# A change to a kernel

A Trainium2 kernel in Tile. Each change is traced through the code before it is run; then its result is given, and at the end why.

## The inputs

From the reference program:

~~~python
D_MODEL = 1024
BATCH = 1
SEQ = 256
DEPTH = 2
HEAD_DIM = 64
RET_DIM = D_MODEL // 4
RET_HEADS = RET_DIM // HEAD_DIM
RET_CHUNK = 128
SSD_DIM = D_MODEL // 2
SSD_HEADS = SSD_DIM // HEAD_DIM
SSD_GROUPS = 2
SSD_STATE = 64
SSD_CONV = 4
SSD_CHUNK = 128
SSD_CONV_DIM = SSD_DIM + 2 * SSD_GROUPS * SSD_STATE
SWA_DIM = D_MODEL // 4
SWA_HEADS = SWA_DIM // HEAD_DIM
SWA_KV_HEADS = 2
SWA_KV_DIM = SWA_KV_HEADS * HEAD_DIM
WINDOW = 128
REL_BUCKETS = 32
REL_MAX_DIST = WINDOW
MIX_DIM = RET_DIM + SSD_DIM + SWA_DIM
IN_SIZES = (RET_DIM, RET_DIM, RET_DIM, RET_DIM,
            SSD_DIM, SSD_CONV_DIM, SSD_HEADS,
            SWA_DIM, SWA_KV_DIM, SWA_KV_DIM)
IN_DIM = sum(IN_SIZES)
D_FF = 2816
N_EXPERTS = 8
TOP_K = 2
D_FF_EXPERT = 3584
N_DENSE = (DEPTH + 1) // 2
N_MOE = DEPTH // 2
DEEPNORM_ALPHA = (2 * DEPTH) ** 0.25
DEEPNORM_BETA = (8 * DEPTH) ** -0.25
LN_EPS = 1e-5
kernel_name = 'hybrid_ret_ssd_swa_moe_deepnorm_adaln'
~~~

The reference program's inputs, by name, type and shape:

~~~text
x: float32 [1, 256, 1024]
c: float32 [1, 1024]
positions: int32 [1, 256]
rel_bias: float32 [32, 4]
w_ada: float32 [2, 1024, 6144]
b_ada: float32 [2, 6144]
w_in: float32 [2, 1024, 2824]
w_out: float32 [2, 1024, 1024]
conv_w: float32 [2, 4, 768]
conv_b: float32 [2, 768]
dt_bias: float32 [2, 8]
a_log: float32 [2, 8]
d_skip: float32 [2, 8]
ssd_norm_w: float32 [2, 512]
sinks: float32 [2, 4]
ln_g: float32 [2, 2, 1024]
ln_b: float32 [2, 2, 1024]
ffn_w_gate: float32 [1, 1024, 2816]
ffn_w_up: float32 [1, 1024, 2816]
ffn_w_down: float32 [1, 2816, 1024]
router_w: float32 [1, 1024, 8]
router_b: float32 [1, 8]
expert_w_gate: float32 [1, 8, 1024, 3584]
expert_w_up: float32 [1, 8, 1024, 3584]
expert_w_down: float32 [1, 8, 3584, 1024]
~~~

## The kernel

This version passes the check below. Parts that the changes do not touch are left out, as marked.

~~~python
import itertools
import math
from collections import deque
from contextlib import ExitStack, contextmanager
import numpy as np
import concourse.bass as bass
import concourse.tile as tile
from concourse import mybir
from concourse._compat import with_exitstack
F32 = mybir.dt.float32
F32R = mybir.dt.float32r
I32 = mybir.dt.int32
# ... lines 13 to 16 left out
P = 128
D = 1024
NK = 8
T = 256
N_EXP = 8
FF_STEPS = 11
EX_STEPS = 7
ALPHA = 4.0 ** 0.25
EPS = 1e-5
NEG = -1e30
ORDERED = {mybir.EngineType.PE, mybir.EngineType.DVE, mybir.EngineType.Activation}
W_HALVES = 5
# ... lines 29 to 37 left out
N_BIG = 4
FIRST_AHEAD = False
ORDER = 28 * "BS"
SMALL = 64
PAIR_AT = (2, 4, 9, 25)
# ... lines 43 to 50 left out
    off, at = {}, 0
# ... lines 52 to 61 left out
def _constants():
# ... lines 63 to 65 left out
    parts["ident"] = np.eye(P, dtype=f)
# ... lines 67 to 79 left out
    own = np.where(i[None, :] <= i[:, None], 0.0, NEG).astype(f)
    prev = np.where(i[None, :] > i[:, None], 0.0, NEG).astype(f)
    parts["swamask"] = np.concatenate([prev, own], 1)
    parts["iota"] = np.broadcast_to(i.astype(f)[None], (P, P))
    parts["iota64"] = np.broadcast_to((i % 64).astype(f)[None], (P, P))
    parts["first"] = np.broadcast_to(np.where(np.arange(8) == 0, 1e6 if FIRST_AHEAD else 0.0, -np.arange(8.0)).astype(f)[None], (P, 8))
# ... lines 86 to 90 left out
    mixer = {k: parts.pop(k) for k in ("decayT", "dq", "swamask")}
# ... lines 92 to 127 left out
def _layout(a):
# ... lines 129 to 131 left out
    rows = []
    for l in range(2):
        rows += [a["b_ada"][l][2048:3072], a["b_ada"][l][5120:6144]]
        rows += [a["ln_g"][l, 0], a["ln_b"][l, 0], a["ln_g"][l, 1], a["ln_b"][l, 1]]
    out["rows"] = np.ascontiguousarray(np.stack(rows))
# ... lines 137 to 142 left out
    for l in range(2):
        w = a["w_in"][l]
        aq = w[:, C_AQ:C_AK].reshape(D, 2, 2, 64).transpose(0, 2, 1, 3).reshape(D, 256)
        cm.append(_kblocks(np.concatenate([w[:, C_XBC:C_DT], aq], 1), 4, 512))
        ak.append(_kblocks(w[:, C_AK:C_AV], 8, 128)[0, 0])
        tm.append(_kblocks(w[:, 0:1024], 4, 512))
        zw = np.concatenate([w[:, C_Z:C_XBC], w[:, C_DT:C_AQ], w[:, C_AV:]], 1)
        zz.append(_kblocks(zw, 4, 324))
# ... lines 151 to 156 left out
    ex = np.empty((N_EXP, EX_STEPS, 6, P, 2048), np.float32)
    for e in range(N_EXP):
        ex[e, :, 0:2] = _kblocks(a["expert_w_gate"][0, e], 4, 512)
        ex[e, :, 2:4] = _kblocks(a["expert_w_up"][0, e], 4, 512)
        ex[e, :, 4:6] = _kblocks(a["expert_w_down"][0, e], 2, 1024)[0].reshape(EX_STEPS, 2, P, 2048)
    out["wexp"] = ex.reshape(N_EXP * EX_STEPS * 6, P, 2048)
    return out, (coff, moff), poff
@with_exitstack
def block_stack_kernel(ctx: ExitStack, tc: tile.TileContext, I, out, coff, poff, cap=P):
    nc = tc.nc
    MULT, ADD, SUB, MAX = ALU.mult, ALU.add, ALU.subtract, ALU.max
    keep = ctx.enter_context(tc.tile_pool(name="keep", bufs=1))
    ring = ctx.enter_context(tc.tile_pool(name="ring", bufs=4))
    wpool = ctx.enter_context(tc.tile_pool(name="wsplit", bufs=W_HALVES))
    work = ctx.enter_context(tc.tile_pool(name="work", bufs=2))
# ... lines 172 to 174 left out
    psC = ctx.enter_context(tc.tile_pool(name="psC", bufs=1, space=bass.MemoryType.PSUM))
    def bankA():
        return psA.tile([P, 512], F32, tag="A", name="A")
    def bankB():
        return psB.tile([P, 512], F32, tag="B", name="B")
    def bankC():
        return psC.tile([P, 512], F32, tag="C", name="C")
# ... lines 182 to 186 left out
    mixc = work.tile([P, 2048], F32, tag="mixc", name="mixc", bufs=1)
# ... lines 188 to 196 left out
    ident, mle, mgt = C("ident"), C("mle"), C("mgt")
    crep = W("crep").rearrange("p (k m) -> p k m", k=NK)
    def slab(tag, name):
        return work.tile([P, 2048], F32, tag=tag, name=name, bufs=1)
    def tokens(tag, name):
        return slab(tag, name).rearrange("p (t d) -> p t d", t=2)
    x_tok = tokens("xa", "x_tok")
    xT = slab("xb", "xT").rearrange("p (k t) -> p k t", k=NK)
    raws = deque([lambda: ring.tile([P, 2048], F32, tag="raw", name="raw")] * 4)
    wpools = deque([wpool] * W_HALVES)
    last = {}
    def more_w(name, n=2):
        scope = tc.tile_pool(name=name, bufs=n)
        pool = scope.__enter__()
        wpools.extend([pool] * n)
        return pool, scope
    def less_w(pool, scope=None):
        while pool in wpools:
            wpools.remove(pool)
        if scope is not None:
# ... lines 217 to 225 stand in the diff
        return raw
    class Halves:
        def __init__(self, tiles, m):
            self.tiles, self.m = tiles, m
        def __getitem__(self, at):
            s = at[1]
            i = s.start // self.m
            return self.tiles[i][:, s.start - i * self.m:s.stop - i * self.m]
    def split(src, n=2048, cuts=1):
        return split_raw(load(src, n), n, cuts)
    def split_half(pool, raw, i, n=2048, cuts=1, eng=nc.vector):
        w = pool.tile([P, 2, 1024], F32R, tag="raw", name="w")
# ... lines 238 to 240 left out
        for at in range(0, h, m):
            s, r = slice(at, at + m), raw[:, h * i + at:h * i + at + m]
# ... lines 243 to 245 left out
    def split_raw(raw, n=2048, cuts=1):
        ws = []
        for i in range(2):
            ws.append(split_half(wpools[0], raw, i, n, cuts))
            wpools.rotate(-1)
        return [Halves(w, n // 2) for w in zip(*ws)]
    class Feed:
# ... lines 253 to 255 left out
        def fill(self, n):
            while True:
                if not self.half:
                    if not self.items or (kind := self.items[0][0]) == "r" and self.n["r"] >= BLOCKS_AHEAD \
                            or kind == "w" and self.n["w"] >= n:
                        return
                    src, pieces = self.items.popleft()[1:]
                    raw = load(src(), pieces=pieces)
                    if kind == "r":
                        self.ready.append((kind, raw))
                        self.n["r"] += 1
                    else:
                        self.half.extend([(raw, 0), (raw, 1)])
                elif self.n["w"] < n:
                    self.ready.append(("w", split_half(wpool, *self.half.popleft())))
                    self.n["w"] += 1
                else:
                    return
        def take(self):
            self.fill(W_HALVES)
# ... lines 276 to 278 left out
    def mm3(ps, a1, a2, b1, b2, start, stop, **kw):
        nc.tensor.matmul(ps, lhsT=a1, rhs=b1, start=start, stop=False, **kw)
        nc.tensor.matmul(ps, lhsT=a1, rhs=b2, start=False, stop=False, **kw)
        last["mm"] = nc.tensor.matmul(ps, lhsT=a2, rhs=b1, start=False, stop=stop, **kw)
    modc = [keep.tile([P, 48], F32, name=f"modc{l}") for l in range(2)]
    def ada_load(l, b):
        raw = ada_pool.tile([P, 2048], F32, tag="ada", name="ada")
        nc.sync.dma_start(out=raw, in_=I["wada"][l, b])
        return raw
    def ada_sum(l, b, bank):
        raw = ada_load(l, b).rearrange("p (k n) -> p k n", k=NK)
        part = ada_pool.tile([P, 256], F32, tag="part", name="part")
        nc.vector.tensor_scalar(part, raw[:, 0, :], crep[:, 0, 0:1], None, op0=MULT)
        for k in range(1, NK):
            nc.vector.scalar_tensor_tensor(part, raw[:, k, :], crep[:, k, 0:1], part, op0=MULT, op1=ADD)
        return bank(), part, C("one")
    def ada_part(l, b, bank, raw=None):
        raw = (ada_load(l, b) if raw is None else raw).rearrange("p (k n) -> p k n", k=NK)
        ps = bank()
        for r in range(2):
            for q in range(4):
                k = 4 * r + q
                nc.tensor.matmul(ps[32 * q:32 * q + 32, 0:256], lhsT=crep[:, k, :], rhs=raw[:, k, :],
                                 start=(r == 0), stop=(r == 1))
        part = ada_pool.tile([P, 256], F32, tag="part", name="part")
        nc.scalar.copy(part, ps[:, 0:256])
# ... lines 305 to 313 left out
    def ada_cols(l, b, on_dve=False):
        ada_emit(l, b, *(ada_sum if on_dve else ada_part)(l, b, bankC))
    def row_load(g, i):
        nc.sync.dma_start(out=g, in_=I["rows"][i:i + 1, :].to_broadcast([P, D]))
        return g
    def gate_tile(part_i):
        if part_i == 0:
            last["pair"] = tokens("pair", "ga")
            return last["pair"][:, 0, :]
        return work.tile([P, D], F32, tag="row", name="gf", bufs=1)
    def ada_rows(l, part_i):
        g = row_load(gate_tile(part_i), 6 * l + part_i)
        for j in range(4):
            ps, part, sel = ada_part(l, (8 if part_i == 0 else 20) + j, bankC)
            nc.tensor.matmul(ps[:, 256:512], lhsT=sel.to_broadcast([P, P]), rhs=part, start=True, stop=True)
            s = slice(256 * j, 256 * j + 256)
            nc.vector.scalar_tensor_tensor(g[:, s], ps[:, 256:512], 1.0, g[:, s], op0=ADD, op1=ADD)
        return g
    def row_products(cols, j, ps):
        for c in range(4):
            nc.tensor.matmul(ps[:, c * P:(c + 1) * P], lhsT=cols[:, 4 * j + c:4 * j + c + 1].to_broadcast([P, P]),
                             rhs=ident, start=True, stop=True)
    def row_evacuate(g, j, ps, scale=1.0):
        nc.scalar.activation(g[:, 512 * j:512 * j + 512], ps, AF.Copy, scale=scale)
    def row_half(g, cols, j, scale=1.0):
        ps = bankC()
        row_products(cols, j, ps)
        row_evacuate(g, j, ps, scale)
# ... lines 342 to 348 left out
    h1 = work.tile([P, NK, T], F32R, tag="h1", name="h1", bufs=1)
    h2 = work.tile([P, NK, T], F32R, tag="h2", name="h2", bufs=1)
    def make_ht(hp, t, R, ac):
        ts = slice(t * P, t * P + P)
        for k4, ht in enumerate(h_rows(hp, t, R, ac)):
            ks = slice(4 * k4, 4 * k4 + 4)
            ia = nc.scalar.copy(h1[:, ks, ts], ht)
            iv = nc.vector.tensor_tensor(h2[:, ks, ts], ht, h1[:, ks, ts].bitcast(F32), op=SUB)
        tail[:] = [ia, iv]
    def h_rows(hp, t, R, ac):
        hts = []
        for k4 in range(2):
            ps = bankB().rearrange("p (c n) -> p c n", c=4)
            for c in range(4):
                k = 4 * k4 + c
                nc.tensor.transpose(ps[:, c, :], R[:, t, k * P:(k + 1) * P], ident)
            ht = hp(k4) if callable(hp) else hp.tile([P, 4, P], F32, tag="h32", name="h32", bufs=4)
            for c in range(4):
                k = 4 * k4 + c
                sc, sh = ac[:, 0, k:k + 1], ac[:, 1, k:k + 1]
                if k4 == 0 or t == 0:
                    nc.scalar.activation(ht[:, c, :], ps[:, c, :], AF.Identity, scale=sc, bias=sh)
                else:
                    nc.vector.tensor_scalar(ht[:, c, :], ps[:, c, :], sc, sh, op0=MULT, op1=ADD)
            hts.append(ht)
# ... lines 374 to 376 left out
    def behind(*what):
        with ExitStack() as st:
            for ins in what or tail:
                st.enter_context(tc.issue_after(ins.ins))
            yield
    def make_h(hp, k, src, sc, sh):
        nc.scalar.activation(h1[:, k, :], src, AF.Identity, scale=sc, bias=sh)
        t = hp.tile([P, T], F32, tag="h32", name="h32", bufs=2)
        nc.vector.tensor_scalar(t, src, sc, sh, op0=MULT, op1=ADD)
# ... lines 386 to 410 left out
    def bias_table():
        scr = dram.tile([4, P, P], F32, name="relscr")
        ps = bankB().rearrange("p (h m) -> p h m", h=4)
# ... lines 414 to 416 left out
        rr = work.tile([P, 4, P], F32, tag="row", name="rr", bufs=1)
# ... lines 418 to 428 left out
    def norm_stats(t, acc, g, xold, R):
        st = work.tile([P, 2, 6], F32, tag="st", name="st")
        for j in range(2):
            s = slice(512 * j, 512 * j + 512)
            nc.vector.tensor_tensor(R[:, t, s], acc[j], g[:, s], op=MULT)
            nc.vector.scalar_tensor_tensor(R[:, t, s], xold[:, t, s], ALPHA, R[:, t, s], op0=MULT, op1=ADD)
            nc.vector.bn_stats(st[:, j, :], R[:, t, s])
        return row_scale(st)
    def row_scale(st):
        ag = work.tile([P, 2], F32, tag="ag", name="ag")
        nc.vector.bn_aggr(ag, st.rearrange("p a b -> p (a b)"))
        rs = work.tile([P, 3], F32, tag="rs", name="rs")
        nc.vector.tensor_scalar(rs[:, 1:2], ag[:, 1:2], EPS, None, op0=ADD)
        nc.vector.tensor_scalar(rs[:, 2:3], ag[:, 0:1], -1.0, None, op0=MULT)
        rsqrt(rs[:, 0:1], rs[:, 1:2])
        nc.gpsimd.tensor_tensor(rs[:, 1:2], rs[:, 2:3], rs[:, 0:1], op=MULT)
        return rs
    def norm_scale(t, R, rs):
        for j in range(2):
            s = slice(512 * j, 512 * j + 512)
            nc.scalar.activation(R[:, t, s], R[:, t, s], AF.Identity, scale=rs[:, 0:1], bias=rs[:, 1:2])
    def next_h(hp, g, xold, R, cols, ahead):
        def follow(t, acc):
            rs = norm_stats(t, acc, g, xold, R)
            if t == 0:
                norm_scale(0, R, rs)
            else:
                ac = cols()
# ... lines 457 to 465 left out
    def affine_rows(R, l, j):
        rows = tokens("pair", "gb")
# ... lines 468 to 470 left out
    def affine_cols(l, j, lm, base):
        ac = work.tile([P, 2, NK], F32, tag="ac", name="ac")
# ... lines 473 to 477 left out
    def tm_products(ps, w, kh, tiles, n, part=(0, 4), ends=(0, NK - 1)):
# ... lines 479 to 486 left out
    def cm_products(ps, w, kh, part=(0, 4)):
# ... lines 488 to 492 left out
    def mixers(l, fill, zw, quads):
        with tc.tile_pool(name=f"mix{l}", bufs=2) as mp:
            def t1(name, shape):
                return mp.tile(shape, F32, tag="t1", name=name, bufs=6)
            def t2(name, shape=None):
                return mp.tile(shape or [P, 512], F32, tag="t2", name=name, bufs=13)
            def t4(name, shape):
                return mp.tile(shape, F32, tag="t4", name=name, bufs=4)
# ... lines 501 to 536 left out
            def convolve(quad, pairs):
                for i in pairs:
                    ps = quad[i % 2]
                    v = t2("cv", [P, 2, T])
                    for c in range(2):
                        ch = 2 * i + c
                        nc.scalar.activation(v[:, c, :], ps[:, c, :], AF.Identity, scale=cw[:, ch, 3:4],
                                             bias=W(f"cb{l}")[:, ch:ch + 1])
# ... lines 545 to 650 left out
            def rotate():
# ... lines 652 to 655 left out
                for t in range(2):
                    src = ra[t].rearrange("p (h a d) -> p h a d", h=8, a=2)
# ... lines 658 to 727 left out
            def retain():
# ... lines 729 to 753 left out
                gs = mp.tile([P, 4, 8], F32, tag="gs", name="gs", bufs=1)
# ... lines 755 to 766 left out
            def attend():
                nonlocal yw
                pw = bankC()
                for t, lg, nb in ((0, lg0, 1), (1, lg1, 2)):
                    pt = t2("pT", [P, 4, P]) if t == 0 else t4("pT", [P, 8, P])
# ... lines 772 to 812 left out
            def small_mix(y, k0):
                yt = y.rearrange("p (t h) d -> p t (h d)", t=2)
# ... lines 815 to 831 left out
    def out_proj(l, between, norm):
        acc = [[bankA(), bankA()] for _ in range(2)]
# ... lines 834 to 856 left out
    def dense_ffn(pre, first, between, norm):
        acc = [[bankA(), bankA()] for _ in range(2)]
        with tc.tile_pool(name="ffn", bufs=2) as fp:
# ... lines 860 to 915 left out
    def route(hp, feed, late, R, ac, g, xold):
        def small(name, dt=F32):
            return work.tile([P, 2, 8], dt, tag=name, name=name, bufs=1)
        lg, mx, fx, s1, s2, S, gate = (small(n) for n in ("lg", "mx", "fx", "sa", "sb", "S", "gate"))
# ... lines 920 to 956 left out
        def follow(t, acc):
            rs = norm_stats(t, acc, g, xold, R)
# ... lines 959 to 962 left out
            xs.append(work.tile([P, 2, D], F32R, tag="h1", name="x1", bufs=1))
            xs.append(work.tile([P, 2, D], F32R, tag="h2", name="x2", bufs=1))
# ... lines 965 to 980 left out
        ps, total = cps
        nc.tensor.matmul(ps[:, 8:16], lhsT=mle, rhs=S[:, 1, :], start=False, stop=True)
        nc.tensor.matmul(total[:, 0:8], lhsT=ones, rhs=S[:, 1, :], start=False, stop=True)
        sv = work.tile([P, 2, 8], F32, tag="sv", name="sv", bufs=1)
        svf, Sf = sv.rearrange("p t e -> p (t e)"), S.rearrange("p t e -> p (t e)")
        nc.vector.tensor_tensor(svf, ps[:, 0:16], Sf, op=MULT)
        nc.vector.tensor_scalar(svf, svf, -1.0, None, op0=ADD)
        def square(name):
            return work.tile([P, 8, 8], F32, tag=name, name=name, bufs=1)
        def row(name, dt=F32):
            return work.tile([P, 8], dt, tag=name, name=name, bufs=1)
        key, rank, off, offi = row("key"), row("rank"), row("off"), row("offi", I32)
        above, at = square("above"), square("at")
        nc.vector.scalar_tensor_tensor(key, total[:, 0:8], 8.0, C("first"), op0=MULT, op1=ADD)
        nc.vector.tensor_tensor(above, key[:, None, :].to_broadcast([P, 8, 8]), key[:, :, None].to_broadcast([P, 8, 8]), op=ALU.is_gt)
        nc.vector.tensor_reduce(rank, above, axis=AX.X, op=ADD)
        nc.vector.tensor_tensor(at, iota[:, 0:8, None].to_broadcast([P, 8, 8]), rank[:, None, :].to_broadcast([P, 8, 8]), op=ALU.is_equal)
        nc.vector.tensor_tensor(above, at, iota[:, None, 0:8].to_broadcast([P, 8, 8]), op=MULT)
        nc.vector.tensor_reduce(off, above, axis=AX.X, op=ADD)
        nc.vector.tensor_scalar(offi, off, float(6 * EX_STEPS), None, op0=MULT)
        for t in range(2):
            gates(t)
        def by_rank(src, name):
            to = small(name)
            for t in range(2):
                nc.vector.tensor_tensor(above, at, src[:, t, None, :].to_broadcast([P, 8, 8]), op=MULT)
# ... lines 1007 to 1011 left out
        cmax = work.tile([P, 1], F32, tag="cmax", name="cmax", bufs=1)
        cint = work.tile([P, 1], I32, tag="cint", name="cint", bufs=1)
# ... lines 1014 to 1017 left out
        nc.vector.tensor_scalar(room, room, float(P), None, op0=ADD)
        return xs, sv, gate, cint, svr, gater, offi, room
    def plan():
        ops, n = [], {"B": 0, "S": 0}
        def at(kind, i):
            return (i // EX_STEPS + (N_BIG if kind == "S" else 0), i % EX_STEPS)
        for c in ORDER:
            i = n[c]
            n[c] += 1
            last = i == EX_STEPS * (N_BIG if c == "B" else N_EXP - N_BIG) - 1
            ops.append((c + "up", *at(c, i)))
            if c == "S" and last:
                ops.append(("Bturn", *at("B", n["B"] - 1)))
                ops.append(("Bdown", *at("B", n["B"] - 1)))
            if i:
                ops.append((c + "down", *at(c, i - 1)))
        return ops + [("Sdown", N_EXP - 1, EX_STEPS - 1)]
    where = {}
    def block(rank, i):
        if FIRST_AHEAD and rank == 0:
            return I["wexp"][i]
        if rank not in where:
            where[rank] = nc.values_load(where["offsets"][0:1, rank:rank + 1], engines=[mybir.EngineType.SP], min_val=0,
                                         max_val=(N_EXP - 1) * EX_STEPS * 6,
                                         skip_runtime_bounds_check_because="an expert's number, from a comparison of counts")
        return I["wexp"][bass.ds(where[rank] + i, 1)].rearrange("o p n -> (o p) n")
    def expert_blocks(ops):
        items = []
        for op, rank, b in ops:
            blocks = {"up": range(0, 4), "down": range(4, 6), "turn": ()}[op[1:]]
            items += [["r" if op[0] == "S" else "w", lambda rank=rank, i=6 * b + i: block(rank, i), 1] for i in blocks]
        items[-1][2] = 2
        return items
    def moe(mp, guests, own, feed, ops, xs, sv, gate, cint, svr, gater, offi, room, ac, acc, gf):
        x1, x2 = xs
        xr = dram.tile([T, D], F32, name="xr")
        for t in range(2):
            nc.gpsimd.dma_start(out=xr[t * P:(t + 1) * P, :], in_=acc[:, t, :])
        def one_hot(col, tag="pr", iota="iota"):
            pr = mp.tile([P, 2, P], F32R, tag=tag, name="pr", bufs=1)
# ... lines 1058 to 1060 left out
        def chosen(pr, k, n):
            ps = bankB()[:, 0:n]
            for t in range(2):
                for xs in (x1, x2):
                    nc.tensor.matmul(ps, lhsT=xs[:, t, k * P:(k + 1) * P], rhs=pr[:, t, 0:n],
                                     start=(t == 0 and xs is x1), stop=(t == 1 and xs is x2))
            return ps
        def affined(o, ps, k):
            if k >= 4:
                nc.scalar.activation(o, ps, AF.Identity, scale=ac[:, 0, k:k + 1], bias=ac[:, 1, k:k + 1])
            else:
                nc.vector.tensor_scalar(o, ps, ac[:, 0, k:k + 1], ac[:, 1, k:k + 1], op0=MULT, op1=ADD)
        def halves(ex):
            ex["he"] = [[mp.tile([P, 4, P], F32R, tag=f"he{i}", name=f"he{i}", bufs=2) for i in range(2)] for _ in range(2)]
        def gather(ex, k, t32, eng=nc.gpsimd):
# ... lines 1076 to 1078 left out
            nc.scalar.copy(a1, t32)
            eng.tensor_tensor(a2, t32, a1.bitcast(F32), op=SUB)
        def fetch(ex):
            ex["rows"] = mp.tile([P, D], F32, tag="srows" if ex["small"] else "brows", name="rows", bufs=1)
            nc.gpsimd.indirect_dma_start(ex["rows"], None, xr, bass.IndirectOffsetOnAxis(ap=ex["ix"], axis=0))
        def turn_rows(ex, k4):
            ps = bankB()
            for c in range(4):
                k = 4 * k4 + c
                nc.tensor.transpose(ps[:, c * P:(c + 1) * P], ex["rows"][:, k * P:(k + 1) * P], ident)
            later(0, turned_rows, ex, k4, ps)
        def turned_rows(ex, k4, ps):
            n = SMALL if ex["small"] else P
            if ex["small"]:
                t = mp.tile([P, 4, n], F32, tag="hs", name="hs", bufs=2)
                ex["he"].append(t)
            else:
                t = mp.tile([P, 4, n], F32, tag="t32", name="t32", bufs=1)
            for c in range(4):
                k = 4 * k4 + c
                nc.vector.tensor_scalar(t[:, c, :], ps[:, c * P:c * P + n], ac[:, 0, k:k + 1], ac[:, 1, k:k + 1], op0=MULT, op1=ADD)
            if not ex["small"]:
                a1, a2 = ex["he"][k4]
                nc.scalar.copy(a1, t)
                nc.vector.tensor_tensor(a2, t, a1.bitcast(F32), op=SUB)
        def slots(ex, gcol, ps):
            p32 = ex["pr"].bitcast(F32)
            for t in range(2):
                nc.tensor.transpose(ps[:, t * P:(t + 1) * P], p32[:, t, :], ident)
# ... lines 1108 to 1111 left out
        def slotted(ex, ps):
            small = ex["small"]
            if ex["r"]:
                ex["ix"] = mp.tile([P, 1], U32, tag="ixs" if small else "ix", name="ix", bufs=1)
                nc.vector.tensor_copy(ex["ix"], ps[:, 257:258])
                fetch(ex)
            pt = mp.tile([P, 2, P], F32 if small else F32R, tag="pts" if small else "pt", name="pt", bufs=2)
            nc.vector.tensor_copy(pt.rearrange("p t n -> p (t n)"), ps[:, 0:256])
            gs = mp.tile([P, 1], F32, tag="gss" if small else "gslot", name="gslot", bufs=2)
            nc.vector.tensor_copy(gs, ps[:, 256:257])
            ex["pt"], ex["gs"] = pt, gs
        due, jobs, held, yp = [], deque(), [], []
        def later(n, f, *args):
            due.append([n, f, args])
        def evacuate():
            if not held:
                return False
            f, ps = held.pop()
            f(ps)
            return True
        def tick(wide=True):
            ready = [d for d in due if d[0] == 0]
            due[:] = [[n - 1, f, args] for n, f, args in due if n > 0]
            for _, f, args in ready:
                f(*args)
            if not evacuate() and wide and jobs:
                products, after = jobs.popleft()
                ps = bankC()
                products(ps)
                held.append((after, ps))
        def up_part(take, he):
            ps = bankB()
            for q in range(4):
                w1, w2 = take()
                for kk in range(2):
                    k = 2 * q + kk
                    s = slice(512 * kk, 512 * kk + 512)
# ... lines 1149 to 1152 left out
        def act(box, ps):
            sg = mp.tile([P, 512], F32, tag="sg", name="sg", bufs=1)
# ... lines 1155 to 1158 left out
        def turn(box):
            ps = bankB()
            for c in range(4):
                nc.tensor.transpose(ps[:, c * P:(c + 1) * P], box["sg"][:, c * P:(c + 1) * P], ident)
            return ps
        def turned(box, ps):
            a1 = mp.tile([P, 512], F32R, tag="a1", name="a1", bufs=1)
            a2 = mp.tile([P, 512], F32R, tag="a2", name="a2", bufs=1)
            nc.scalar.copy(a1, ps)
            nc.vector.tensor_tensor(a2, ps, a1.bitcast(F32), op=SUB)
            box["a"] = [a.rearrange("p (c n) -> p c n", c=4) for a in (a1, a2)]
        def down(take, box, first, last):
            a, y = box["a"], box["ex"]["y"]
            for c in range(4):
                w = take()
                for j in range(2):
                    s = slice(512 * j, 512 * j + 512)
                    mm3(y[j], a[0][:, c, :], a[1][:, c, :], w[0][:, s], w[1][:, s], first and c == 0, last and c == 3)
                tick()
        def up_small(ex):
            box, ps = dict(ex=ex), bankB()
            for q in range(4):
                raw = feed.take()
                g, kh = q // 2, q % 2
                for kk in range(4):
                    k = 4 * kh + kk
                    for h in range(2):
                        nc.tensor.matmul(ps[64 * h:64 * h + 64, 256 * g:256 * g + 256], lhsT=ex["he"][k // 4][:, k % 4, :],
                                         rhs=raw[:, 512 * kk + 256 * h:512 * kk + 256 * h + 256], start=(k == 0), stop=(k == NK - 1))
                if q == 3:
                    later(0, act_small, box, ps)
                    later(0, gated_small, box, ps)
                tick(False)
            return box
        def act_small(box, ps):
            box["sg"] = mp.tile([P, 256], F32, tag="sgs", name="sgs", bufs=1)
            nc.scalar.activation(box["sg"], ps[:, 0:256], AF.Silu)
        def gated_small(box, ps):
            nc.vector.tensor_tensor(box["sg"], ps[:, 256:512], box["sg"], op=MULT)
            jobs.appendleft((lambda ps: turn_small(box, ps), lambda ps: turned_small(box, ps)))
        def turn_small(box, ps):
            for c in range(2):
                nc.tensor.transpose(ps[:, c * P:(c + 1) * P], box["sg"][:, c * P:(c + 1) * P], ident)
# ... lines 1202 to 1211 stand in the diff
                                         rhs=raw[:, 1024 * c + 512 * j:1024 * c + 512 * j + 512],
                                         start=(first and h == 0 and c == 0), stop=(last and h == 1 and c == 1))
                tick(False)
        def scaled(ex, j, step, eng=nc.vector):
            s = slice(512 * j, 512 * j + 512)
            if step == 0:
                yt = yp[0].tile([P, 512], F32, tag="yt", name="yt")
                nc.vector.scalar_tensor_tensor(yt, ex["y"][j], ex["gs"], gf[:, s], op0=MULT, op1=MULT)
                ex["y", j] = [yt]
            elif step == 1:
                y1 = yp[0].tile([P, 512], F32R, tag="y1", name="y1")
                nc.scalar.copy(y1, ex["y", j][0])
                ex["y", j].append(y1)
            else:
                yt, y1 = ex["y", j]
                y2 = yp[0].tile([P, 512], F32R, tag="y2", name="y2")
                eng.tensor_tensor(y2, yt, y1.bitcast(F32), op=SUB)
                ex["y", j] = y1, y2
        def scatter(ex, j, t, ps):
            ys = ex["y", j]
            for y in ys:
                nc.tensor.matmul(ps, lhsT=ex["pt"][:, t, :], rhs=y, start=(y is ys[0]), stop=(y is ys[-1]))
        def collect(j, t, ps):
            s = slice(512 * j, 512 * j + 512)
            nc.vector.tensor_tensor(acc[:, t, s], ps, acc[:, t, s], op=ADD)
        def output(ex, j, step=0):
            if step < 3:
                scaled(ex, j, step, nc.gpsimd)
                return later(2 if step == 2 else 0, output, ex, j, step + 1)
            def products(ps, t):
                scatter(ex, j, t, ps)
                if (j, t) == (0, 1):
                    later(0, output, ex, 1)
            for t in range(2):
                jobs.append((lambda ps, t=t: products(ps, t), lambda ps, t=t: collect(j, t, ps)))
        def scaled_small(ex):
            yt = yp[0].tile([P, 512], F32, tag="yts", name="yts")
            for j in range(2):
                r = slice(64 * j, 64 * j + 64)
                nc.vector.scalar_tensor_tensor(yt[r, :], ex["y"][r, :], ex["gs"][r, :], gf[r, 512 * j:512 * j + 512], op0=MULT, op1=MULT)
            ex["yt"] = yt
        def scatter_small(ex, j, t, ps):
            r = slice(64 * j, 64 * j + 64)
            nc.tensor.matmul(ps, lhsT=ex["pt"][r, t, :], rhs=ex["yt"][r, :], start=True, stop=True)
        def output_small(ex):
            scaled_small(ex)
            for j, t in itertools.product(range(2), range(2)):
                jobs.append((lambda ps, j=j, t=t: scatter_small(ex, j, t, ps), lambda ps, j=j, t=t: collect(j, t, ps)))
        def rank_col(src, r):
            return lambda t: src[:, t, r:r + 1]
        def start(r):
            small = r >= N_BIG
            s, g = (sv, gate) if FIRST_AHEAD and r == 0 else (svr, gater)
            ex = dict(r=r, small=small, he=[], pr=one_hot(rank_col(s, r), *(("prs", "iota64") if small else ())))
            jobs.append((lambda ps: slots(ex, rank_col(g, r), ps), lambda ps: slotted(ex, ps)))
            return ex
        def gathers(ex):
            if not ex["small"]:
                halves(ex)
            for k4 in range(2):
                later(1 + k4, turn_rows, ex, k4)
        def rows_job(rows, i, j):
            cols = W(("lng10", "lnb10")[i])
            def after(ps):
                row_evacuate(rows[:, i, :], j, ps, ALPHA)
                if (i, j) == (1, 1):
                    affine(acc, rows)
            jobs.append((lambda ps: row_products(cols, j, ps), after))
        def experts():
            banks = [bankA() for _ in range(4)]
            ex = {0: start(0)}
            halves(ex[0])
            t32 = mp.tile([P, 4, P], F32, tag="t32", name="t32", bufs=1)
            for k in range(NK):
                gather(ex[0], k, t32, nc.vector if k >= 4 else nc.gpsimd)
            raws.extend([lambda: slab("h1", "raw"), lambda: slab("h2", "raw")])
            looked, wanted = [N_BIG], [N_BIG]
            boxes = {}
            for op, r, b in ops[:-1]:
                i = r * EX_STEPS + b
                box = boxes.get((r, b))
                if op == "Bup":
                    if i == PAIR_AT[0] or i == PAIR_AT[3]:
                        raws.remove(guests[0])
                    if i == PAIR_AT[1]:
                        rows = tokens("pair", "gb")
                        for a, j in itertools.product(range(2), range(2)):
# ... lines 1299 to 1304 stand in the diff
                        yp.append(own())
                    if looked:
                        e = looked.pop()
                        ex[e] = start(e)
                    if b == HOT_AT and r + 1 < N_BIG:
                        ex[r + 1] = start(r + 1)
                    box = boxes[r, b] = dict(ex=ex[r])
                    ps = up_part(feed.take, ex[r]["he"])
                    if i:
# ... lines 1314 to 1328 stand in the diff
                    later(0, turned, box, turn(box))
                    while due:
                        tick()
                elif op == "Bdown":
                    if b == 0:
                        ex[r]["y"] = [banks[2 * r % 3], banks[(2 * r + 1) % 3]]
                    down(feed.take, box, b == 0, b == EX_STEPS - 1)
                    if b == EX_STEPS - 1 and r < N_BIG - 1:
                        later(SCALE_AT, output, ex[r], 0)
                elif op == "Sup":
                    boxes[r, b] = up_small(ex[r])
                    if r + 1 < N_EXP and b in (HOT_AT, EX_STEPS - 1):
                        (looked if b == HOT_AT else wanted).append(r + 1)
                elif op == "Sdown":
                    if b == 0:
                        ex[r]["y"] = banks[3]
                    down_small(box, b == 0, b == EX_STEPS - 1)
                    if b == EX_STEPS - 1:
                        later(0, output_small, ex[r])
# ... lines 1348 to 1374 stand in the diff
                gc = mp.tile([P, 2, 1], F32, tag="gc", name="gc", bufs=1)
                nc.vector.tensor_copy(full, room[:, bass.ds(e, 1)])
                nc.vector.tensor_copy(sc, sv[:, :, bass.ds(e, 1)])
                nc.vector.tensor_scalar(sc, sc, full, None, op0=SUB)
                nc.vector.tensor_copy(gc, gate[:, :, bass.ds(e, 1)])
                ex = dict(r=1, small=False, pr=one_hot(lambda t: sc[:, t, :]), y=[bankA(), bankA()])
                ps = bankC()
                slots(ex, lambda t: gc[:, t, :], ps)
                slotted(ex, ps)
                gathers(ex)
                while due:
                    tick()
                for b in range(EX_STEPS):
                    def block(i):
                        return lambda: I["wexp"][bass.ds(e * (6 * EX_STEPS) + (6 * b + i), 1)].rearrange("o p n -> (o p) n")
                    over, box = Feed(("w", block(i), 1) for i in range(6)), dict(ex=ex)
                    act(box, up_part(over.take, ex["he"]))
                    gated(box, up_part(over.take, ex["he"]))
                    turned(box, turn(box))
                    down(over.take, box, b == 0, b == EX_STEPS - 1)
                for j in range(2):
                    for step in range(3):
                        scaled(ex, j, step)
                    for t in range(2):
# ... lines 1399 to 1407 stand in the diff
    zb, quads = [], {}
    def first_products():
        order = ["a0", "a4", "a1", "a5", "x0", "z0", "a2", "q2", "a6", "q0", "a3", "a7", "x1", "z1", "q3", "q1", "cst"]
        free = {"a": 2, "w": 4}
        raws, ws, parts = {}, {}, {}
        banks = itertools.cycle((bankB, bankC))
        def fetch():
            while order:
                kind, j = order[0][0], int(order[0][1]) if len(order[0]) == 2 else 0
                room = "a" if order[0] in ("a0", "a4", "a2", "a6", "a7") else "w"
                if kind in "azq":
                    if free[room] == 0:
                        return
                    free[room] -= 1
                name = order.pop(0)
                if room == "a":
                    raws[name] = ada_load(0, j)
                elif kind == "a":
                    raws[name] = load(I["wada"][0, j])
                elif kind == "z":
                    raws[name] = load(I["wz"][0, 1, j], 4 * 324)
                elif kind == "q":
                    raws[name] = load(I["wcm"][0, j // 2, j % 2])
# ... lines 1431 to 1437 left out
        def part(b):
            parts[b] = ada_part(0, b, next(banks), raws.pop(f"a{b}"))
            free["a" if b in (0, 4, 2, 6, 7) else "w"] += 1
            fetch()
        def emit(b):
            ada_emit(0, b, *parts.pop(b))
# ... lines 1444 to 1446 left out
        def halve(name):
            ws[name] = split_raw(raws.pop(name), 4 * 324 if name[0] == "z" else 2048, FIRST_CUTS)
            free["w"] += 1
# ... lines 1450 to 1457 left out
        zb.extend((bankB(), bankB()))
# ... lines 1459 to 1466 left out
    with tc.tile_pool(name="tables", bufs=1) as sp:
        with tc.manual_schedule(engines=ORDERED | {mybir.EngineType.SP}):
# ... lines 1469 to 1471 left out
    for l in range(2):
        g_box = {}
        def fill(part, l=l):
            if part == "fill_h":
                with behind(last["load"]):
                    for b in (12, 16, 13, 17, 14, 18, 15, 19):
                        ada_cols(l, b)
            elif part == "tables":
                with behind(last["load"], last["mm"]):
                    bias_table()
            elif part == "x_tok":
                with behind(last["load"]):
                    nc.sync.dma_start(out=x_tok.rearrange("p t d -> p (t d)"), in_=I["xtok"])
            else:
                i = 0 if part == "fill_a" else 1
                with behind(last["load"]):
                    g_box["af"[i]] = ada_rows(l, i) if l == 0 else gate_row(l, i)
        mixers(l, fill, zw, quads if l == 0 else None)
        if l == 0:
            wx = more_w("wx0")
        Rn = tokens("xb", "R")
        ac = affine_cols(l, 0, l, 24)
        xold = R
        if l == 0:
            first = bankB()
# ... lines 1497 to 1500 left out
            def ahead_z():
                box.append([bankA(), bankA()])
                tm_products(box[0], ws[0], 0, (0,), 324)
            pre, ws, box = [], [], []
            with tc.manual_schedule(engines=ORDERED):
                out_proj(0, split_ffn, next_h(wx[0], g_box["a"], xold, Rn, lambda: ac, lambda: up_products(first, 0, 0, pre[0])))
            R = Rn
            affine_rows(R, 0, 0)
            gf = g_box["f"]
            Rn2 = tokens("xa", "R")
            dense_ffn(pre, first, split_z, next_h(wx[0], gf, R, Rn2, lambda: affine_cols(0, 1, 1, 0), ahead_z))
# ... lines 1512 to 1515 left out
            R = Rn2
# ... lines 1517 to 1520 left out
        else:
            def hp(k4, spare=last["pair"][:, 1, :]):
                return spare[:, 512 * k4:512 * k4 + 512].rearrange("p (c n) -> p c n", c=4)
            with tc.tile_pool(name="ring2", bufs=RING2) as ring2, tc.tile_pool(name="moe", bufs=2) as mp, ExitStack() as owns:
                lent = tc.tile_pool(name="lent", bufs=1)
                lent_pool = lent.__enter__()
                guests = [lambda: slab("pair", "raw"), raw_slot(lent_pool)]
                def own():
                    lent.__exit__(None, None, None)
                    return owns.enter_context(tc.tile_pool(name="own", bufs=1))
                late = [raw_slot(ring2)] * RING2 + [lambda: slab("mixc", "raw"), lambda: slab("xa", "raw")]
                with tc.manual_schedule(engines=ORDERED):
                    ops = plan()
                    feed = Feed(expert_blocks(ops))
                    routed = route(hp, feed, late, Rn, ac, g_box["a"], xold)
                    where["offsets"] = routed[6]
                less_w(wx[0])
                less_w(wy[0])
                i = raws.index(late[-1])
                for pool, n in ((wy[0], 6 - W_HALVES), (wx[0], 2)):
                    for _ in range(n):
# ... lines 1542 to 1566 stand in the diff
    import concourse.bacc as bacc
    from concourse.bass_utils import run_bass_kernel_spmd
    a = {k: np.asarray(v) for k, v in inputs.items()}
    arrays, coff, poff = _layout(a)
    nc = bacc.Bacc("TRN2", target_bir_lowering=False, num_devices=1)
    I = {}
    send = {}
    for k, v in arrays.items():
        v = np.ascontiguousarray(v)
        send[f"in_{k}"] = v
        I[k] = nc.dram_tensor(f"in_{k}", v.shape, mybir.dt.from_np(v.dtype), kind="ExternalInput").ap()
    out = nc.dram_tensor("out_0", (T, D), F32, kind="ExternalOutput").ap()
# ... lines 1579 to 1582 left out
~~~

## The check

Each version is built for the chip and then run in the instruction-level simulator with its race detector on. The run must end, and the outputs must be finite and agree with the reference within bounds. A version can fail by a data race, a semaphore race, a deadlock, NaN or inf, wrong values, a read of memory that it has not written, or a refusal by the build. The simulator fills memory that was never written with NaN and refuses most reads of bytes that still belong to an earlier tile. Tile gives a tile its slot at its first write; tiles of one tag take their slots in the order in which the code first writes them, while other ready work may be reordered; a deadlock over slots is found when the kernel is built. The race detector takes semaphore waits and drains, with what follows from them, as order. Queue order serves between TensorE's matmuls and transposes, except in the row-tile case below; on another engine it does not order a compute instruction's write after an earlier compute instruction's read, whatever the distance. It also counts as data races, when nothing orders them, two engines on one PSUM bank and 32-partition quadrant, reads included; two matmuls from different row tiles of one tiling mode into one bank and quadrant; and two Pool instructions in which different Q7 cores both read or both write the same 16 partitions, the cores being counted from each operand's start partition. A wait on an engine's compute instruction covers its earlier compute instructions. Most reads of SBUF or PSUM bytes last written under another tensor's name are refused, padding included.

## Change 1, to the kernel above

~~~diff
--- before.py
+++ after.py
@@ -217,9 +217,12 @@
             scope.__exit__(None, None, None)
     def raw_slot(pool):
         return lambda: pool.tile([P, 2048], F32, tag="raw", name="raw")
-    def load(src, n=2048, pieces=1):
+    def take_slot():
         raw = raws[0]()
         raws.rotate(-1)
+        return raw
+    def load(src, n=2048, pieces=1):
+        raw = take_slot()
         for i in range(pieces):
             s = slice(n // pieces * i, n // pieces * (i + 1))
             last["load"] = nc.sync.dma_start(out=raw[:, s], in_=src[:, s])
@@ -1202,10 +1205,12 @@
         def turned_small(box, ps):
             box["a"] = mp.tile([P, 2, P], F32, tag="as", name="as", bufs=1)
             nc.vector.tensor_copy(box["a"].rearrange("p c n -> p (c n)"), ps[:, 0:256])
-        def down_small(box, first, last):
+        def down_small(box, first, last, between=None):
             y = box["ex"]["y"]
             for h in range(2):
                 raw = feed.take()
+                if h == 1 and between is not None:
+                    between()
                 for c in range(2):
                     for j in range(2):
                         nc.tensor.matmul(y[64 * j:64 * j + 64, :], lhsT=box["a"][:, c, 64 * h:64 * h + 64],
@@ -1299,6 +1304,8 @@
                             rows_job(rows, a, j)
                     if i == PAIR_AT[2]:
                         raws.append(guests[0])
+                    if i == PAIR_AT[3] + 2:
+                        last_rows.append(tokens("pair", "gb"))
                     if i == OWN_AT[0]:
                         raws.remove(guests[1])
                     if i == OWN_AT[1]:
@@ -1314,15 +1321,13 @@
                         prior = boxes[(i - 1) // EX_STEPS, (i - 1) % EX_STEPS]
                         later(0, turned, prior, turn(prior))
                     later(0, act, box, ps)
-                    if wanted and not i and ORDER[1] == "S":
+                    if wanted and (i or ORDER[1] == "S"):
                         gathers(ex[wanted.pop()])
                     ps = up_part(feed.take, ex[r]["he"])
                     if i:
                         later(0, gated, box, ps)
                     else:
                         gated(box, ps)
-                    if i and wanted:
-                        gathers(ex[wanted.pop()])
                     if b == EX_STEPS - 1 and r + 1 < N_BIG:
                         gathers(ex[r + 1])
                 elif op == "Bturn":
@@ -1348,27 +1353,50 @@
             while due or jobs or held:
                 tick()
             big, small = ex[N_BIG - 1], ex[N_EXP - 1]
+            free = take_slot()
+            gf2 = free[:, 0:512]
             for j in range(2):
-                for step in range(3):
-                    scaled(big, j, step)
-                for t in range(2):
-                    ps = (bankB, bankC)[t]()
-                    scatter(big, j, t, ps)
-                    collect(j, t, ps)
-            down_small(boxes[N_EXP - 1, EX_STEPS - 1], False, True)
-            scaled_small(small)
-            for j, t in itertools.product(range(2), range(2)):
-                ps = (bankB, bankC, bankB, bankB)[2 * j + t]()
-                scatter_small(small, j, t, ps)
-                collect(j, t, ps)
-                stat(t, j)
-        st = [work.tile([P, 2, 6], F32, tag="st", name="st") for _ in range(2)]
-        def stat(t, j):
-            nc.vector.bn_stats(st[t][:, j, :], acc[:, t, 512 * j:512 * j + 512])
+                r = slice(64 * j, 64 * j + 64)
+                nc.scalar.copy(gf2[r, :], gf[r, 512 * j:512 * j + 512])
+            for j in range(2):
+                yt = free[:, 512 + 512 * j:1024 + 512 * j]
+                nc.vector.scalar_tensor_tensor(yt, big["y"][j], big["gs"], gf[:, 512 * j:512 * j + 512], op0=MULT, op1=MULT)
+                big["y", j] = [yt]
+            def ahead():
+                for t, j in itertools.product(range(2), range(2)):
+                    ps = done[t, j] = (bankC if (t, j) == (1, 1) else bankB)()
+                    nc.tensor.matmul(ps, lhsT=ident, rhs=acc[:, t, 512 * j:512 * j + 512], start=True, stop=False)
+                    nc.tensor.matmul(ps, lhsT=big["pt"][:, t, :].bitcast(F32), rhs=big["y", j][0], start=False, stop=False)
+            feed.fill(W_HALVES)
+            for i in range(2):
+                row_load(last_rows[0][:, i, :], 10 + i)
+            down_small(boxes[N_EXP - 1, EX_STEPS - 1], False, True, ahead)
+            yt = free[:, 1536:2048]
+            nc.vector.scalar_tensor_tensor(yt, small["y"], small["gs"], gf2, op0=MULT, op1=MULT)
+            for t, j in itertools.product(range(2), range(2)):
+                r = slice(64 * j, 64 * j + 64)
+                nc.tensor.matmul(done[t, j], lhsT=small["pt"][r, t, :], rhs=yt[r, :], start=False, stop=True)
+            finish(lambda t, j: done[t, j])
+        done = {}
+        def finish(of):
+            o, rs = take_slot().rearrange("p (t d) -> p t d", t=2), []
+            for t in range(2):
+                st = work.tile([P, 2, 6], F32, tag="st", name="st")
+                for j in range(2):
+                    nc.vector.bn_stats(st[:, j, :], of(t, j))
+                rs.append(row_scale(st))
+            for t, j in itertools.product(range(2), range(2)):
+                s = slice(512 * j, 512 * j + 512)
+                nc.vector.scalar_tensor_tensor(o[:, t, s], of(t, j), rs[t][:, 2:3], last_rows[0][:, 0, s], op0=ADD, op1=MULT)
+                nc.vector.scalar_tensor_tensor(o[:, t, s], o[:, t, s], rs[t][:, 0:1], last_rows[0][:, 1, s], op0=MULT, op1=ADD)
+                nc.sync.dma_start(out=out[t * P:(t + 1) * P, s], in_=o[:, t, s])
+        last_rows = []
         with tc.manual_schedule(engines=ORDERED | {mybir.EngineType.SP}):
             experts()
         cnt = nc.values_load(cint[0:1, 0:1], min_val=0, max_val=T, skip_runtime_bounds_check_because="a count of tokens")
         with tc.If(cnt > cap):
+            for t, j in itertools.product(range(2), range(2)):
+                nc.vector.tensor_copy(acc[:, t, 512 * j:512 * j + 512], done[t, j])
             with tc.For_i(0, N_EXP, 1) as e:
                 sc = mp.tile([P, 2, 1], F32, tag="sc", name="sc", bufs=1)
                 full = mp.tile([P, 1], F32, tag="full", name="full", bufs=1)
@@ -1399,9 +1427,8 @@
                         ps = bankC()
                         scatter(ex, j, t, ps)
                         collect(j, t, ps)
-            for t, j in itertools.product(range(2), range(2)):
-                stat(t, j)
-        return st
+        with tc.If(cnt > cap):
+            finish(lambda t, j: acc[:, t, 512 * j:512 * j + 512])
     wy = more_w("wy", 6 - W_HALVES)
     ada_scope = tc.tile_pool(name="ada", bufs=2)
     ada_pool = ada_scope.__enter__()
@@ -1542,25 +1569,7 @@
                         raws.insert(i, raw_slot(pool))
                 for slot in reversed(guests):
                     raws.insert(raws.index(late[-1]) + 1, slot)
-                st = moe(mp, guests, own, feed, ops, *routed, ac, Rn, g_box["f"])
-            rows = tokens("pair", "gb")
-            for i in range(2):
-                row_load(rows[:, i, :], 6 * l + 4 + i)
-            with tc.manual_schedule(engines=ORDERED | {mybir.EngineType.SP}):
-                rs = [row_scale(st[t]) for t in range(2)]
-                for t, j in ((0, 1), (0, 0), (1, 0), (1, 1)):
-                    s = slice(512 * j, 512 * j + 512)
-                    r = Rn[:, t, s]
-                    if (t, j) == (0, 1):
-                        nc.scalar.activation(r, r, AF.Identity, scale=rs[t][:, 0:1], bias=rs[t][:, 1:2])
-                        nc.gpsimd.tensor_tensor(r, r, rows[:, 0, s], op=MULT)
-                        nc.gpsimd.tensor_tensor(r, r, rows[:, 1, s], op=ADD)
-                    else:
-                        nc.vector.scalar_tensor_tensor(r, r, rs[t][:, 2:3], rows[:, 0, s], op0=ADD, op1=MULT)
-                        nc.vector.scalar_tensor_tensor(r, r, rs[t][:, 0:1], rows[:, 1, s], op0=MULT, op1=ADD)
-                for t, j in ((0, 0), (1, 0), (0, 1), (1, 1)):
-                    s = slice(512 * j, 512 * j + 512)
-                    nc.sync.dma_start(out=out[t * P:(t + 1) * P, s], in_=Rn[:, t, s])
+                moe(mp, guests, own, feed, ops, *routed, ac, Rn, g_box["f"])
     less_w(*wx)
     less_w(*wy)
 def kernel(**inputs):
~~~

### Trace

1. Hunks in order.
 - `take_slot()` is factored out of `load`: same pop and rotation of `raws`.
 - `down_small` gains `between`, called at h == 1 after `feed.take()`.
 - At `i == PAIR_AT[3] + 2` = 27 a "pair" tile goes into `last_rows`.
 - Small experts' `gathers` move ahead of the second `up_part` for i > 0.
 - The tail of `experts` uses a raw slot `free` (gf2, two big yt, one small yt), four PSUM groups `done[t, j]` (three bankB, one bankC), and row loads 10 and 11.
 - `finish` does the statistics, normalisation and store from `done`.
 - The overflow `tc.If` copies `done` to `acc`; a second If calls `finish` on `acc`. The old epilogue goes.

2. Names. `done`, `finish` and `last_rows` are bound in `moe` after `def experts()` but before the call `experts()`. `last_rows` is filled only if i = 27 occurs: 4 big experts × 7 steps give Bup i = 0..27, and the last Bup is in `ops[:-1]`, since only the final Sdown is cut. `last_rows[0]` therefore exists when `row_load` uses it.

3. Does the "pair" tag (bufs=1) clash? `guests[0]` leaves `raws` at i = 2, the gb rows use the slab from 4, the guest returns at 9 and leaves at 25. No "pair" tile is created after the one at 27. Its first write is the SP `row_load`, which follows `feed.fill` and waits for the readers of the last guest block. Those readers are expert products already issued on PE, except perhaps some of the last Sdown. Could SP then wait on a product that itself waits on SP? The last two blocks are loaded by `feed.fill(W_HALVES)` before the row loads, so no. Rows 10 and 11 equal the old `6 * l + 4 + i` with l = 1.

4. `free = take_slot()` takes the oldest entry of `raws`. At most the last Sdown's two blocks can still be pending, and `raws` holds more than that: four ring slots and the late slots. The oldest tile's readers are therefore earlier PE work, already in program order. Columns: gf2 0:512, big yt 512:1024 and 1024:1536, small yt 1536:2048; all disjoint, and 2048 is the width. Writers before readers: ACT fills both partition halves of gf2, then DVE reads it. `o = take_slot()` takes the following entry with the same argument.

5. Moved gathers, i = 7 (the first with `wanted` refilled, by Sup b = 6 at S index 6). The due list is then turned (0), act (0), turn_rows k4=0 (1), turn_rows k4=1 (2). First tick: turned and act empty two banks. Second: turn_rows 0 takes a bank. Third: turn_rows 1 comes before turned_rows 0 in the list, so it takes another bank while the second `up_part` holds one. Three bankB tiles are live. Does psB hold three? Its line is left out. At i = 0 the old code already gathered before the second `up_part` (`ORDER[1]` is "S") with the same peak in the same list order, so this demand is not new in number.

6. "hs" has bufs=2. Expert 4's two tiles are last read by Sup (4, 6), which is ahead of Bup 7 on PE; the new writes are on DVE behind that release. Expert 5's `rows` come from `start` at an earlier Bup, through `looked`. Sup (5, 0) comes after Bup 7 and the four ticks of Bdown, so both `he` entries are appended in order.

7. The bank count for `done`. `ahead` takes bankB for (0,0), (0,1), (1,0) and bankC for (1,1), all live until `finish`. Beside them: `banks`, four bankA tiles. The loop `while due or jobs or held` has emptied everything else, and `tick(False)` in `down_small` finds no due work. The total is 4 + 3 + 1 = 8 banks, exactly what PSUM has per the Trainium skill's PSUM page. With psB at two, the (1,0) matmul would wait for a release that follows later PE work and the build would deadlock; step 5's peak of three in passing code fits three slots but does not show them.

8. The accumulation. Each bank has its own group: ident × acc with start=True, big pt × yt with start=False, then small pt × yt with stop=True. start clears bank × quadrants, and no other group shares the bank. The calls between, h == 1 of `down_small`, write `banks[3]`. In values, ident gives acc, pt is a 0/1 transpose, and its bitcast to F32 pairs with an F32 rhs. The yt products match the old `scaled`, without the F32R split.

9. Row tiles. The last matmul contracts 64 partitions, `r = 64 * j`. For j = 1 it is the row tile at 64, into a bank where a 128-row matmul wrote before. The check names two row tiles of one tiling mode; 128-row and 64-row are different modes, and each `done` tile is written from only one 64-row tile. The order between them is therefore queue order, which serves.

10. Small yt: `small["y"]` holds j = 0 on rows 0–63 and j = 1 on 64–127, gf2 is laid out the same way, and gs is doubled through iota64. One PSUM input per DVE instruction; `big["y"]` sits in banks 6 % 3 = 0 and 7 % 3 = 1, apart from `banks[3]`.

11. `finish`: bn_stats reads one full PSUM bank on DVE. (x + rs[2]) × g is (x − mean) × g, then × rs[0] + b, the old formula; `rs[:, 2:3]` is not overwritten by the GpSimd product, which writes column 1. Two "rs" slots (work, bufs=2) serve the two t. GpSimd touches SBUF only. Stores wait on the DVE writes.

12. The overflow block. `done` is allocated outside the If and last read inside by `tensor_copy`; the loop then wants bankB and bankC in those same slots. If the release of `done` could only stand after the If, the build would find a slot deadlock. The release depends on all accessors, the copies come before the loop in the body, and the printed lines do not show where a release stands for an outer tile. This stays an open risk.

13. If overflow is taken, `finish` writes `out` twice by SP DMAs. The Trainium skill's DMA page says one queue does not order two DMAs, so a wait is needed; Tile generates waits for tracked accesses, across a loop and a second If here. The second If follows the first, whose loop has barriers at its back edges. Nothing printed drops that order.

14. Weighing. No certain fault was met: names, slots, banks, values and row tiles close. The riskiest new access is the late use of three bankB at once, which the equal peak at i = 0 of the passing code and the eight-bank total make likely to fit. What remains is the release of `done` inside the If, which would show as a deadlock at build. The forecast is a pass.

Verdict before the run: it passes the check (chance of passing: 70 in 100).

### Result

The version deadlocked.

~~~text
DeadlockException: Deadlock detected!
Tile C_11494 (needed by I-11470, BassTileLoopBlock from kernel.py::1400) is waiting for a slot of tag 'C' (without tag= or offset=, a tile's tag is its name) of pool 'psC' (bufs=1); all of that tag's slots are held by C_11412.
If the tiles on a line above must be live at the same time, raise bufs= for their tag or give some of them another tag.
  line 1588, in kernel: with tile.TileContext(nc) as tc:
~~~

## Trying a fix

Step 12's open risk: line 1400 is the overflow `tc.For_i`, C_11494 its `bankC()` tile, and C_11412 likely `done[1, 1]`, in psC's single slot. The copies need an If of their own, so that all four `done` tiles, the bankB ones too, can be released before the loop's If.

~~~diff
--- before.py
+++ after.py
@@ -1398,4 +1398,5 @@
             for t, j in itertools.product(range(2), range(2)):
                 nc.vector.tensor_copy(acc[:, t, 512 * j:512 * j + 512], done[t, j])
+        with tc.If(cnt > cap):
             with tc.For_i(0, N_EXP, 1) as e:
                 sc = mp.tile([P, 2, 1], F32, tag="sc", name="sc", bufs=1)
~~~

The last accessors of all four `done` tiles now stand in an If that closes before the loop's If opens, so their releases can come between the two and free the psC slot and the bankB slots. No tile is added, and the copies stay conditional on the same count. The remaining risks are a release held past the second If, and a fault in `finish` on the overflow path that the deadlock hid. A pass is likely. Chance of passing: 77 in 100.

The patched version passed the check.

The run confirms that ending the If after the copies removes the deadlock and that the bankB slots suffice; nothing was run on a chip, and the result does not show whether the overflow branch was taken. The patch cures the fault; the count is now tested by three Ifs where the change had two. "The copies need an If of their own" is too strong: by the code, copies placed before the If would also end the reads outside it.

## Why change 1 failed

The contents of an If are scheduled as one discrete unit, and a tile's release depends on all its accessors. A tile written outside an If and last read inside it is therefore not free for a loop in that same If, even when the read comes first; the run bears this out. Before the change, `collect` emptied every such bank into `acc` inside `experts()`, so the If began with no PSUM tile left to read.

On a chip. The build stops while the instructions are being ordered, so no program exists and nothing reaches a chip.

The trace in hindsight. Step 12 named the failing place and its mechanism, then left it "an open risk", and step 14 forecast a pass. The printed code had the facts: `done` written in `experts()`, its last reader inside `tc.If`, `name="psC", bufs=1`, and `bankC()` again in the loop of that If. With an If scheduled as a discrete unit, that should have weighed more than the long list of closed steps.

Step 13 rests the order of the two stores on the waits that Tile generates, which is the sound reason. Step 7's inference of three bankB slots fits the patched version, which also keeps three `done` tiles in bankB. Its "all live until `finish`" is false: the last readers of `done` are the copies inside the `tc.If`, as step 12 says, so the eight-bank count did not cover the loop.

Steps 3 and 4 take the readers of a raw block for PE work, which need not be so. In `fill` a block of kind "w" goes to `split_half`, whose default engine is `nc.vector`, and the products read the halves that it makes. The deadlock does not turn on this.

To carry over. When a change carries a tile from outside into a `tc.If` for its last read, check whether anything in that If, here a loop, needs the same tag, and whether the tag has a slot to spare while the outer tile is still held.
